# A change to a kernel

A Trainium2 kernel in Tile. Each change is traced through the code before it is run; then its result is given, and at the end why.

## The inputs

From the reference program:

~~~python
D_MODEL = 2048
BATCH = 1
SEQ = 256
DEPTH = 1
HEAD_DIM = 64
N_MIX_HEADS = D_MODEL // HEAD_DIM
A_HEADS = 3 * N_MIX_HEADS // 8
B_GROUPS = N_MIX_HEADS // 4
C_HEADS = N_MIX_HEADS - A_HEADS - B_GROUPS
A_WIDTH = A_HEADS * HEAD_DIM
B_WIDTH = B_GROUPS * HEAD_DIM
C_WIDTH = C_HEADS * HEAD_DIM
D_MIX = A_WIDTH + B_WIDTH + C_WIDTH
DILATED_PATTERNS = ((128, 1), (512, 4), (2048, 16))
BLOCK = 128
REL_BUCKETS = 32
REL_MAX_DISTANCE = 2048
CHUNK = 128
W_LORA = 64
A_LORA = 64
G_LORA = 256
C_LORA = W_LORA + A_LORA + G_LORA
C_IN_COLS = 3 * C_WIDTH + C_LORA
RWKV_GN_EPS = 64e-5
MEM_TOKENS = 256
MEM_HEADS = 4
MEM_HEAD_DIM = 128
MEM_INNER = MEM_HEADS * MEM_HEAD_DIM
D_FF = 5632
CONV_WIDTH = 3
IN_COLS = 3 * A_WIDTH + 2 * B_WIDTH + C_IN_COLS
NORM_EPS = 1e-6
NEG_INF = -1e30
DEPTH_2 = 2
HEAD_DIM_2 = 128
WINDOW = 128
RMS_EPS = 1e-6
NEG_INF_2 = -1e30
SWA_HEADS = 8
SWA_KV_HEADS = 2
SWA_WIDTH = SWA_HEADS * HEAD_DIM_2
SWA_KV_WIDTH = SWA_KV_HEADS * HEAD_DIM_2
def setup_inputs(seed=0):
    out = dict(first_inputs(seed))
    for name, value in second_inputs(seed + 1).items():
        if name != "x":
            out[name + "_2"] = value
    return out
def setup_inputs(seed=0):
    import zlib
    import numpy as np
    out = dict(_drawn_inputs(seed))
    spreads = {}
    factors = {'rwkv_a0': 3.366,
     'rwkv_k_k': 8.0,
     'rwkv_ln_bias': 8.0,
     'ffn_conv_b': 7.701,
     'norm_g_2': 8.0,
     'swa_sink_2': 8.0,
     'mla_q_norm_2': 8.0,
     'mla_w_uq_2': 3.237,
     'mla_kv_norm_2': 8.0,
     'diff_lambda_2': 2.766,
     'diff_subln_2': 8.0,
     'final_norm_2': 2.865}
    for name, (base, spread) in spreads.items():
        noise = np.random.default_rng([zlib.crc32(name.encode()), seed]).standard_normal(out[name].shape)
        drawn = base * np.exp(spread * noise) if base else spread * noise
        out[name] = jnp.asarray(drawn.astype(out[name].dtype))
    for name, factor in factors.items():
        out[name] = (out[name] * factor).astype(out[name].dtype)
    return out
~~~

## The kernel

This version passes the check below. Parts that the changes do not touch are left out, as marked.

~~~python
import math
from contextlib import ExitStack
import numpy as np
import concourse.bass as bass
import concourse.tile as tile
from concourse import mybir
F32 = mybir.dt.float32
F32R = mybir.dt.float32r
I32 = mybir.dt.int32
AF = mybir.ActivationFunctionType
ALU = mybir.AluOpType
AX = mybir.AxisListType
PSUM = bass.MemoryType.PSUM
# ... lines 14 to 83 left out
def pack(W, chunks, name):
# ... lines 85 to 92 left out
    return np.ascontiguousarray(np.concatenate(out))
GC = {}
_o = 0
for _n, _w in (("mem", 16), ("g0", 16), ("g2", 16), ("g4", 16), ("n0", 16), ("n1", 16), ("og", 16),
# ... lines 97 to 99 left out
GCW = _o
def consts():
    c = {}
    i = np.arange(128)
    ident = np.eye(128, dtype=np.float32)
    le = (i[:, None] <= i[None, :])
    lt = (i[:, None] < i[None, :])
    cumm = np.where(le, -0.5 * EM5, 0.5 * EM5).astype(np.float32)
    bi, bj = i[:, None], i[None, :]
    bm = [(bi // b == bj // b) for b in (16, 32)]
    off = [(bi // (2 * b) == bj // (2 * b)) & (bi % (2 * b) >= b) & (bj % (2 * b) < b) for b in (16, 32)]
# ... lines 111 to 117 stand in the diff
    scaled = np.log(np.maximum(d, 1) / half) / np.log(2048 / half)
    large = np.minimum(half + (scaled * (32 - half)).astype(np.int32), 31)
    bucket = np.where(d < half, d, large)
    oh = np.zeros((32, 256), np.float32)
    oh[bucket, np.arange(256)] = 1.0
    c["conehot"] = oh
    cnt = (d <= 128).astype(np.int64) + (d % 4 == 0) + (d % 16 == 0)
    lnc = np.full((12, 384), NEG, np.float32)
    lnc[:, :256] = np.where(cnt > 0, np.log(np.maximum(cnt, 1)), NEG).astype(np.float32)
    c["clnc"] = lnc
    inv = (np.float32(10000.0) ** (-np.arange(0, 64, 2, dtype=np.float32) / np.float32(64))).astype(np.float32)
    c["cinv"] = inv.reshape(1, 32)
    return c
def prep(inp):
    g = lambda k: np.asarray(inp[k])
    a = {}
    x, mem = g("x")[0], g("mem")[0]
    fm = lambda z: np.ascontiguousarray(z.reshape(256, 16, 128).transpose(2, 1, 0))
    a["xT"], a["x"], a["memT"] = fm(x), np.ascontiguousarray(x), fm(mem)
    sg, ng = g("sandwich_gains")[0], g("norm_g_2")
    qn, kn = g("mla_q_norm_2"), g("mla_kv_norm_2")
    og = np.concatenate([g("attn_out_gain")[0], g("sgu_out_gain")[0], np.ones(768, np.float32)])
    col = lambda v: v.reshape(-1, 128).T
    a["gcol"] = np.ascontiguousarray(np.concatenate(
        [col(v) for v in (g("mem_src_gain")[0], sg[0], sg[2], sg[4], ng[0], ng[1], og, qn[0], qn[1], kn[0], kn[1])], axis=1))
    a["grow"] = np.ascontiguousarray(np.stack([sg[1], sg[3], sg[5], g("final_norm_2")]))
# ... lines 144 to 160 left out
    a["mu"] = np.ascontiguousarray(np.concatenate([mu[[j - C0 for j in c]] for c in C_CHUNKS]))
    a["rrow"] = np.ascontiguousarray(np.stack([
        g("rwkv_k_k")[0], g("rwkv_k_a")[0], g("rwkv_r_k")[0].reshape(768), g("rwkv_ln_gain")[0], g("rwkv_ln_bias")[0]]))
    a["wup"] = np.ascontiguousarray(np.concatenate([g("rwkv_w_up")[0], g("rwkv_w0")[0][None]], axis=0))
    a["aup"] = np.ascontiguousarray(np.concatenate([g("rwkv_a_up")[0], g("rwkv_a0")[0][None]], axis=0))
    a["gup"] = np.ascontiguousarray(g("rwkv_g_up")[0].reshape(2, 128, 768).transpose(1, 0, 2))
    a["relb"] = np.ascontiguousarray(g("rel_bias_table"))
    a["sgw"] = np.ascontiguousarray(g("sgu_w")[0].transpose(2, 0, 1))
    a["sgb"] = np.ascontiguousarray(g("sgu_b")[0].T)
    a["sgn"] = np.ascontiguousarray(g("sgu_norm_gain"))
    cw, cb = g("ffn_conv_w")[0], g("ffn_conv_b")[0]
    a["conv"] = np.ascontiguousarray(np.stack([cw[0], cw[1], cw[2], cb]).reshape(4, 88, 128).transpose(2, 1, 0))
    a["pos"] = np.ascontiguousarray(g("positions_2").reshape(1, 256))
    a["sink"] = np.ascontiguousarray(g("swa_sink_2"))
    a["lamp"] = np.ascontiguousarray(g("diff_lambda_2").reshape(2, 256))
    a["subln"] = np.ascontiguousarray(g("diff_subln_2"))
    a.update(consts())
    return a
class Builder:
    def __init__(self, tc, A, out, dbg=None, upto=99):
        self.tc, self.nc, self.A, self.out = tc, tc.nc, A, out
        self.dbg = dbg or {}
        self.upto = upto
        self.flip = 0
        self.wn = 0
        self.pshare = 0
        self.order = None
# ... lines 188 to 193 stand in the diff
        if side:
            kw["side"] = side
        return self.tc.tile_pool(name=name, bufs=bufs, reuse_waits="tile", **kw)
    def dump(self, name, ap):
        if name in self.dbg:
            self.nc.sync.dma_start(self.dbg[name], ap)
    def mark(self, s):
        self.dbg["_m"].append((s, self.nc.next_id())) if "_m" in self.dbg else None
    def bank(self, tag=None):
# ... lines 203 to 209 stand in the diff
        return (self.smp if tag == "sm" else self.sm8).tile([128, 16], F32, tag=tag, name="rs")[:, :w]
    def copy(self, out, in_, eng=None):
        if eng is None:
            self.flip ^= 1
            eng = "a" if self.flip else "v"
        if eng == "a":
# ... lines 216 to 218 left out
    def split(self, h, l, src, eng=None):
        self.nc.scalar.copy(h, src)
        (eng or self.nc.vector).tensor_tensor(out=l, in0=src, in1=h.bitcast(F32), op=ALU.subtract)
    def rsqrt(self, y, h, al=None):
# ... lines 223 to 226 left out
        nc.vector.tensor_scalar(out=t.bitcast(I32), in0=h.bitcast(I32), scalar1=1, scalar2=None, op0=ALU.logical_shift_right)
        nc.vector.tensor_scalar(out=y.bitcast(I32), in0=t.bitcast(I32), scalar1=-1.0, scalar2=float(0x5F3759DF - 2 ** 22 - 2 ** 31), op0=ALU.mult, op1=ALU.add)
# ... lines 229 to 252 left out
    def wload(self, name, ci, gi):
        off, kn, n = woff(name, ci, gi)
        def ring(tag, dt, bufs):
            b2 = self.wbufs2[0 if tag == "wr" else 1]
            i = self.wcount[tag] = self.wcount[tag] + 1
            two = b2 and i * b2 % (bufs + b2) < b2
            return (self.wp2 if two else self.wp).tile([128, 1024], dt, tag=tag, name=tag, bufs=b2 if two else bufs)[:, :kn * n]
        r = ring("wr", F32, 3)
        self.nc.sync.dma_start(r, self.A[name][off:off + 128 * kn * n].rearrange("(p f) -> p f", p=128))
        h, l = ring("wh", F32R, 3), ring("wl", F32R, 3)
        self.wn += 1
        self.split(h, l, r, self.nc.gpsimd if self.wn % 10 < self.pshare else None)
        v = lambda z: z.rearrange("p (k n) -> p k n", k=kn)
        return v(h), v(l)
    def mm3(self, ps, xh, xl, wh, wl, first, last):
        mm = self.nc.tensor.matmul
        mm(ps, xh, wh, start=first, stop=False)
        mm(ps, xh, wl, start=False, stop=False)
        mm(ps, xl, wh, start=False, stop=last)
    def gemm(self, name, chunks, xs, evac, lag=0, pre=None):
        kt, ns, g = WSPEC[name]
        gs = gran(kt, g)
        G = len(gs)
        for ci in chunks:
            self.mark((name, ci))
            n = ns[ci]
            lg = min(lag, G) if ci == chunks[-1] else 0
            ps = [self.ps_acc.tile([128, 512], F32, tag="acc", name="acc")[:, :n] for _ in range(2)]
            order = []
            for i in range(G + lg):
                if i < G:
                    order.append((0, i))
                if i >= lg:
                    order.append((1, i - lg))
            w = {}
            for t, gi in order:
# ... lines 289 to 297 left out
                if gi == G - 1:
# ... lines 299 to 310 left out
    def gcol(self, name):
        o, w = GC[name]
        return self.gc[:, o:o + w]
    def put_T(self, hT, t, k0, src, gain=None, tag=None):
# ... lines 315 to 317 left out
        while i < n:
            g, s = (k0 + i) // 4, (k0 + i) % 4
            m = min(n - i, 4 - s)
            ps = self.bank(tag).rearrange("p (k n) -> p k n", k=4)[:, :m]
            for j in range(m):
                nc.tensor.transpose(ps[:, j], src[:, 128 * (i + j):128 * (i + j) + 128], self.ident)
            h, l = self.hT_tile(hT, t, g)
            if gain is None:
                self.split(h[:, s:s + m], l[:, s:s + m], ps)
            else:
                for j in range(m):
                    gc = gain[:, k0 + i + j:k0 + i + j + 1]
                    nc.scalar.activation(h[:, s + j], ps[:, j], AF.Copy, scale=gc)
                    nc.vector.scalar_tensor_tensor(out=l[:, s + j], in0=ps[:, j], scalar=gc, in1=h[:, s + j].bitcast(F32), op0=ALU.mult, op1=ALU.subtract)
            i += m
    def ssq(self, acc, src, j=None):
        j = self.junk(src) if j is None else j
        self.nc.scalar.activation(j, src, AF.Square, accum_out=acc)
    def junk(self, src):
        return self.tmpp.tile([128, 512], F32, tag="junk", name="junk", bufs=1)[:, :src.shape[1]]
    def col_squares(self, acc, f, pool):
        sq = pool.tile([128, 2, 256], F32, tag="sq" if acc else "sqs", name="sq", bufs=1)
        self.nc.scalar.activation(sq, f, AF.Square)
        if acc:
            self.nc.gpsimd.tensor_tensor(out=acc[0], in0=acc[0], in1=sq, op=ALU.add)
        else:
            acc.append(sq)
    def col_rstd(self, acc):
        ps = self.bank()[:, :2]
        for t in range(2):
            for k in range(2):
                self.nc.tensor.matmul(ps[:, t:t + 1], acc[0][:, k, 128 * t:128 * t + 128], self.one, start=k == 0, stop=k == 1)
        r = self.rstd(ps, D)
        return [r[:, t:t + 1] for t in range(2)]
    def resid(self, t, y, ssy, gain, hT):
        nc = self.nc
        self.mark(('resid', t))
# ... lines 355 to 363 left out
    def run(self):
        nc, tc, A = self.nc, self.tc, self.A
        with ExitStack() as st:
            self.st = st
            E = st.enter_context
            cst = E(self.pool("cst"))
            self.wp = E(self.pool("wp"))
# ... lines 371 to 377 stand in the diff
            self.drp = E(self.pool("dr", 1, DRAM))
            self.gc = cst.tile([128, GCW], F32, name="gc")
            nc.scalar.dma_start(self.gc, A["gcol"])
            one = self.one = cst.tile([128, 1], F32, name="one")
            nc.vector.memset(one, 1.0)
            nc.scalar.copy(one, one)
            self.ident = cst.tile([128, 128], F32, name="ident")
# ... lines 385 to 392 left out
def mixer(B):
    nc, tc, A = B.nc, B.tc, B.A
    mm, tr = nc.tensor.matmul, nc.tensor.transpose
    stt, tt, ts = nc.vector.scalar_tensor_tensor, nc.vector.tensor_tensor, nc.vector.tensor_scalar
    ptt = nc.gpsimd.tensor_tensor
    dr = B.drp
    o_d = dr.tile([2, 128, D], F32, name="od")
    vec_d = dr.tile([12, 384], F32, name="vecd")
    toe_d = dr.tile([12, 128 * 385], F32, name="toed")
# ... lines 402 to 407 stand in the diff
    def A_(tag, shape, bufs=1, name=None):
        return pa.tile([128] + shape, F32, tag=tag, name=name or tag, bufs=bufs)
    def B_(tag, shape, bufs=1, name=None):
        return pb.tile([128] + shape, F32, tag=tag, name=name or tag, bufs=bufs)
# ... lines 412 to 425 stand in the diff
    rs = []
    def ev_c(ci, t, ps):
        n = cns[ci]
        tag = {2: "v01", 5: "v2"}.get(ci, "rk")
        z = A_("rk", [512], 4)[:, :n] if tag == "rk" else B_(tag, [n], 2)
# ... lines 431 to 434 left out
        if t == 0:
            nc.gpsimd.memset(zs[0:1], 0.0)
            off = sum(cns[:ci])
            mub = A_("mub", [512])[:, :n]
            nc.sync.dma_start(mub, A["mu"][off:off + n].unsqueeze(0).to_broadcast([128, n]))
# ... lines 440 to 443 left out
    def mix(ci):
        B.mark(('mix', ci))
# ... lines 446 to 451 left out
    def lora(t):
        B.mark(('lora', t))
        lo = zc[0, t]
        l = A_("sa", [512], 2, "lt")[:, :384]
        nc.scalar.activation(l[:, :64], lo[:, :64], AF.Tanh)
        nc.scalar.activation(l[:, 128:384], lo[:, 128:384], AF.Sigmoid)
        nc.gpsimd.tensor_copy(l[:, 64:128], lo[:, 64:128])
        b = B.bank()
        tr(b[:64, 0:128], l[:, 0:64], B.ident)
        tr(b[:64, 128:256], l[:, 64:128], B.ident)
        tr(b[:, 256:384], l[:, 128:256], B.ident)
        tr(b[:, 384:512], l[:, 256:384], B.ident)
# ... lines 464 to 468 left out
    U = {}
    H4 = [128, 4, 64]
    def hb(ap):
        return ap.unsqueeze(2).to_broadcast(H4)
# ... lines 473 to 475 left out
    def unit_consts(g):
        c = A_("rows", [3, 256])
        nc.scalar.dma_start(c, A["rrow"][:3, 256 * g:256 * g + 256].unsqueeze(0).to_broadcast([128, 3, 256]))
        ln = B_("ln", [2, 256], 2)
        nc.scalar.dma_start(ln, A["rrow"][3:, 256 * g:256 * g + 256].unsqueeze(0).to_broadcast([128, 2, 256]))
        wa = A_("wa", [2, 256])[:65]
        nc.scalar.dma_start(wa[:, 0], A["wup"][:, 256 * g:256 * g + 256])
        nc.scalar.dma_start(wa[:, 1], A["aup"][:, 256 * g:256 * g + 256])
        wg = A_("wg", [2, 256])
        nc.scalar.dma_start(wg, A["gup"][:, :, 256 * g:256 * g + 256])
        rows[g] = (c, wa, wg, ln)
    def pre(t, g):
        B.mark(('pre', t, g))
        u = U[t, g] = {}
        c, wa, wg, _ = rows[g]
        rkz = zc[{0: 1, 1: 3, 2: 4}[g], t]
# ... lines 492 to 509 stand in the diff
        eX = A_("e", [256], 5, "eX")
        stt(out=eX, in0=sw, scalar=EM5, in1=b[:, :256], op0=ALU.mult, op1=ALU.add)
# ... lines 512 to 518 stand in the diff
        nc.vector.tensor_copy(hc, bs[:, :2])
        u["hc"] = hc
        kk = A_("kk", [256])
        tt(out=kk, in0=k, in1=c[:, 0], op=ALU.mult)
        sq = A_("sq", [256])
        nc.scalar.activation(sq, kk, AF.Square)
# ... lines 525 to 530 left out
        tt(out=h4(kk), in0=h4(kk), in1=hb(rc), op=ALU.mult)
        t1 = A_("t1", [256])
        stt(out=t1, in0=a, scalar=1.0, in1=c[:, 1], op0=ALU.subtract, op1=ALU.mult)
        stt(out=k, in0=t1, scalar=1.0, in1=k, op0=ALU.add, op1=ALU.mult)
        tt(out=a, in0=kk, in1=a, op=ALU.mult)
# ... lines 536 to 538 left out
        u["bo"] = B.sm8.tile([128, 16], F32, tag="bo", name="bo")[:, :4]
        nc.vector.tensor_reduce(out=u["bo"], in_=h4(sq), axis=AX.X, op=ALU.add)
        tt(out=eP, in0=r, in1=eP, op=ALU.mult)
        stt(out=eX, in0=kk, scalar=-1.0, in1=eX, op0=ALU.mult, op1=ALU.mult)
        be = (B_("bk", [256], 4, "be") if t == 0 else A_("e", [256], 5, "be"))
        ka = (B_("bk", [256], 4, "ka") if t == 0 else A_("e", [256], 5, "ka"))
# ... lines 545 to 551 stand in the diff
            tr(b1[:, 256 * p + 128:256 * p + 256], eP[:, s], B.ident)
            tr(b2[:, 256 * p:256 * p + 128], be[:, s], B.ident)
            tr(b2[:, 256 * p + 128:256 * p + 256], ka[:, s], B.ident)
        u["art"] = B_(f"art{t}", [2, 256], 1 + t)
        u["bkt"] = B_(f"bkt{t}", [2, 256])
# ... lines 557 to 574 stand in the diff
        for t in range(2):
            for h in range(4):
                s = gd[g][t]
                nc.sync.dma_start(X[32 * t + 8 * h:32 * t + 8 * h + 8].rearrange("p (i j) -> p i j", i=16),
                                  bass.AP(tensor=s.tensor, offset=s.offset + 128 * h, ap=[[16 * 512 + 16, 8], [512, 16], [1, 16]]))
        W = B_("MX", [512], 1)[:64]
        M = B_("M16", [64])[:64]
        def at(a, off, dims):
            return bass.AP(tensor=a.tensor, offset=a.offset + off, ap=[a.ap[0]] + dims)
# ... lines 584 to 605 left out
    def inv(g):
        B.mark(('inv', g))
        def spread(x, n, m, out):
            tt(out=out.rearrange("p h (b j) -> p h b j", j=n), in0=x.unsqueeze(2).to_broadcast([128, 4, 128 // n, n]),
               in1=m.rearrange("p (b j) -> p b j", j=n).unsqueeze(1).to_broadcast([128, 4, 128 // n, n]), op=ALU.mult)
            return out
        def comp(n):
            return B_("cT", [4, 64], 6)[:, :, :n]
        v4 = lambda b, n, o=0: b[:, 4 * n * o:4 * n * (o + 1)].rearrange("p (h j) -> p h j", h=4)
        X, T, TT = [None, None], [None, None], [None, None]
        for t in range(2):
            s = ud[g][t]
# ... lines 618 to 639 stand in the diff
                for h in range(4):
                    mm(Q[:, h], MX[:, h], TT[t][:, h], start=True, stop=True)
                T2, TT2 = comp(2 * n), comp(2 * n)
                nc.scalar.activation(T2[:, :, n:], T[t], AF.Copy, scale=lower[li])
                nc.scalar.activation(TT2[:, :, :n], TT[t], AF.Copy, scale=upper[li])
                stt(out=T2[:, :, :n], in0=T[t], scalar=upper[li], in1=P, op0=ALU.mult, op1=ALU.add)
                stt(out=TT2[:, :, n:], in0=TT[t], scalar=lower[li], in1=Q, op0=ALU.mult, op1=ALU.add)
                T[t], TT[t] = T2, TT2
                if li == 0:
# ... lines 649 to 665 stand in the diff
    def chain(t, g):
# ... lines 667 to 679 stand in the diff
        B.copy(rhs, b[:, :256])
        b = B.bank()
        for h in range(4):
            mm(b[:, 64 * h:64 * h + 64], TT[:, h], rhs[:, 64 * h:64 * h + 64], start=True, stop=True)
        sa = B_("ch", [256], 3, "sav")
        B.copy(sa, b[:, :256])
        if t == 0:
            b = B.bank()
            for h in range(4):
                p, e = h // 2, 64 * (h % 2)
                o = b[e:e + 64, 64 * p:64 * p + 64]
                s = slice(64 * h, 64 * h + 64)
                mm(o, u["be"][:, s], sa[:, s], start=True, stop=False)
                mm(o, u["ka"][:, s], v[:, s], start=False, stop=True)
            ex = B.sm(2)
            tt(out=ex, in0=U[0, g]["hc"], in1=U[1, g]["hc"], op=ALU.add)
            nc.scalar.activation(ex, ex, AF.Exp)
            S = u["S"] = B_("S", [4, 64], 2)
            nc.gpsimd.memset(S, 0.0)
            for e in range(2):
                r = slice(64 * e, 64 * e + 64)
                tt(out=S[r, e::2], in0=b[r, :128].rearrange("p (a n) -> p a n", a=2),
                   in1=ex[r].unsqueeze(2).to_broadcast([64, 2, 64]), op=ALU.mult)
        b = B.bank()
        for h in range(4):
# ... lines 705 to 712 stand in the diff
        nc.scalar.copy(y, b[:, :256])
        m = B.sm(4)
        nc.vector.tensor_reduce(out=m, in_=h4(y), axis=AX.X, op=ALU.add)
        ts(out=m, in0=m, scalar1=-1.0 / 64, scalar2=None, op0=ALU.mult)
        tt(out=h4(y), in0=h4(y), in1=hb(m), op=ALU.add)
        q = B_("yq", [256], 2)
# ... lines 719 to 722 left out
        tt(out=h4(y), in0=h4(y), in1=hb(r), op=ALU.mult)
        q = B_("yq", [256], 2)
        ptt(out=h4(q), in0=h4(v), in1=hb(u["bo"]), op=ALU.mult)
        ptt(out=q, in0=q, in1=ln[:, 1], op=ALU.add)
        tt(out=y, in0=y, in1=ln[:, 0], op=ALU.mult)
        tt(out=y, in0=y, in1=q, op=ALU.add)
        tt(out=y, in0=y, in1=u["g"], op=ALU.mult)
        nc.sync.dma_start(o_d[t, :, 1280 + 256 * g:1536 + 256 * g], y)
        if t == 1:
            B.dump(f"oc{g}", y)
    def rwkv_pre(g):
        unit_consts(g)
        for t in range(2):
# ... lines 736 to 746 stand in the diff
    asm = lambda w: B.sm8.tile([128, 16], F32, tag="asm", name="asm")[:, :w]
    def ev_a(ci, t, ps):
        if ci in (1, 4):
            nh = 8 if ci == 1 else 4
            v = C_(f"va{ci}", [nh, 65], 2)
            nc.scalar.activation(v[:, :, :64], ps.rearrange("p (h d) -> p h d", d=64), AF.Copy, scale=rs[t])
# ... lines 753 to 759 left out
        for j in range(4):
            tr(b[:, 128 * j:128 * j + 128], z[:, 128 * j:128 * j + 128], B.ident)
# ... lines 762 to 765 left out
    def attn(g):
        B.mark(('attn', g))
        for e in range(2):
            bias = C_("bias", [2, 256])
            s = toe_d[4 * g + e:4 * g + e + 1, 127:383]
            nc.scalar.dma_start(bias, bass.AP(tensor=s.tensor, offset=s.offset, ap=[[384, 128], [2 * 128 * 385, 2], [1, 256]]))
            r = slice(64 * e, 64 * e + 64)
            for t in range(2):
# ... lines 774 to 777 left out
                for i in range(2):
                    for kt in range(nk):
                        mm(b[:, i, 128 * kt:128 * kt + 128], qkT[t, g][r, i], qkT[kt, g][r, 2 + i], start=True, stop=True)
# ... lines 781 to 787 left out
                for kt in range(nk):
                    for i in range(2):
                        tr(b[:, 256 * kt + 128 * i:256 * kt + 128 * i + 128], P[:, i, 128 * kt:128 * kt + 128], B.ident)
# ... lines 791 to 793 left out
                for i in range(2):
                    for kt in range(nk):
                        mm(b[:, i], PT[:, kt, i], va[kt, g][:, 2 * i + e], start=kt == 0, stop=kt == nk - 1)
                rc = asm(2)
                nc.vector.reciprocal(out=rc.unsqueeze(2), in_=b[:, :, 64:65])
                o = C_("oa", [2, 64], 2)
                tt(out=o, in0=b[:, :, :64], in1=rc.unsqueeze(2).to_broadcast([128, 2, 64]), op=ALU.mult)
# ... lines 801 to 803 left out
                nc.sync.dma_start(bass.AP(tensor=s.tensor, offset=s.offset, ap=[[D, 128], [128, 2], [1, 64]]), o)
    u_t, g_t = {}, {}
    def sgu(t):
        B.mark(('sgu', t))
# ... lines 808 to 817 left out
        tt(out=g, in0=g, in1=sgn, op=ALU.mult)
        b = abank()
        for h in range(8):
            mm(b[:, 64 * h:64 * h + 64], wc[:, h, :], g[:, 64 * h:64 * h + 64], start=True, stop=True)
        tt(out=g.rearrange("p (h d) -> p h d", h=8), in0=b.rearrange("p (h d) -> p h d", h=8),
           in1=sgb.unsqueeze(2).to_broadcast([128, 8, 64]), op=ALU.add)
        tt(out=g, in0=g, in1=u_t[t], op=ALU.mult)
# ... lines 825 to 831 left out
    def ev_b(ci, t, ps):
        z = gp.tile([128, 512], F32, tag="su" if ci == 0 else "sg", name="sz", bufs=2)
# ... lines 834 to 840 left out
    def load_x(ci, gi):
        f = xp0.tile([128, 2, 256], F32, tag="xf", name="xf")
        k = slice(2 * gi, 2 * gi + 2)
        nc.sync.dma_start(f, A["xT"][:, k, :])
        fg = xp0.tile([128, 2, 256], F32, tag="xg", name="xg")
        tt(out=fg, in0=f, in1=g0[:, k].unsqueeze(2).to_broadcast([128, 2, 256]), op=ALU.mult)
        for t in range(2):
            h, l = B.hT_tile(hT, t, gi // 2)
            i = 2 * (gi % 2)
            B.split(h[:, i:i + 2], l[:, i:i + 2], fg[:, :, 128 * t:128 * t + 128])
        B.col_squares(xst, f, xp0)
    def ev_c0(ci, t, ps):
        if not rs:
            rs.extend(B.col_rstd(xst))
            nc.sync.dma_start(B.ident, A["ident"])
            nc.sync.dma_start(cmat, A["cmat"])
# ... lines 857 to 865 stand in the diff
    lora(1)
    B.gemm("w_c", [1], xs, ev_c)
    mix(1)
    xq.close()
    gq = ExitStack()
    gp = gq.enter_context(B.pool("sgu"))
    wc = gp.tile([128, 8, 128], F32, name="wc")
    sgb = gp.tile([128, 8], F32, name="sgb")
    sgn = gp.tile([128, 512], F32, name="sgn")
    def setup_b():
# ... lines 876 to 882 stand in the diff
        nc.scalar.dma_start(relb, A["relb"])
        nc.scalar.dma_start(oneh, A["conehot"])
        nc.scalar.dma_start(lnc, A["clnc"])
        b = abank()
        mm(b[:12, :256], relb, oneh, start=True, stop=True)
        tt(out=lnc[:, :256], in0=b[:12, :256], in1=lnc[:, :256], op=ALU.add)
        nc.sync.dma_start(vec_d, lnc)
        nc.sync.dma_start(bass.AP(tensor=toe_d.tensor, offset=toe_d.offset, ap=[[128 * 385, 12], [385, 128], [1, 384]]),
                          vec_d.unsqueeze(1).to_broadcast([12, 128, 384]))
    pc = None
    def C_(tag, shape, bufs=1, name=None):
        nonlocal pc
        if pc is None:
            gq.close()
            pc = E(B.pool("at"))
        return pc.tile([128] + shape, F32, tag=tag, name=name or tag, bufs=bufs)
    def gc(*cs):
        for c in cs:
            B.gemm("w_c", [c], xs, ev_c)
            mix(c)
    def ga(*cs):
# ... lines 904 to 916 stand in the diff
    B.xpool = B.st.enter_context(B.pool("xp", side="right"))
    B.wp2 = B.st.enter_context(B.pool("w2", side="right"))
    B.wbufs2 = B.wb2
    B.tmpp = B.st.enter_context(B.pool("tmp", 2, side="right"))
    md = ExitStack()
    p1 = md.enter_context(B.pool("md1", 1, side="right"))
    B.xr = [B.xpool.tile([128, D], F32, name=f"x{t}") for t in range(2)]
    for t in range(2):
        nc.scalar.dma_start(B.xr[t], A["x"][128 * t:128 * t + 128, :])
    kT = p1.tile([128, 4, 256], F32, name="kT")
    vM = p1.tile([128, 2, 512], F32, name="vM")
    ys = [p1.tile([128, D], F32, name=f"y{t}") for t in range(2)]
    ss = [p1.tile([128, 4], F32, name=f"ss{t}") for t in range(2)]
    oT = B.new_hT(hp2)
    ogc = B.gcol("og")
    for c in (3, 4, 0, 1, 2, 5, 6, 7):
        for t in range(2):
# ... lines 934 to 941 left out
            B.put_T(oT, t, 2 * c, ol, ogc if c < 5 else None, "sa" if c < 7 else "sd")
    def gbc(i):
        def f(ci):
            g = p1.tile([128, 512], F32, tag=f"gbc{ci % 2}", name="gbc")
            nc.scalar.dma_start(g, A["grow"][i:i + 1, 512 * ci:512 * ci + 512].to_broadcast([128, 512]))
# ... lines 947 to 963 left out
    B.gemm("w_o", [0, 1, 2, 3], B.xs(oT), post(0, B.gcol("g2"), hT2, rs2, "x1"), lag=B.lag)
    ow.close()
    p2 = md.enter_context(B.pool("md2", 2))
# ... lines 967 to 971 left out
    for g in range(4):
        nc.sync.dma_start(memf[g], A["memT"][:, 4 * g:4 * g + 4, :])
        for k in range(0, 4, 2):
            B.col_squares(mst, memf[g][:, k:k + 2], p2)
        nc.gpsimd.tensor_tensor(out=memf[g], in0=memf[g], in1=gm[:, 4 * g:4 * g + 4].unsqueeze(2).to_broadcast([128, 4, 256]), op=ALU.mult)
    rsm = B.col_rstd(mst)
    cur = {}
    def prep_m(ci, gi):
        h = m3.tile([128, 2, 256], F32R, tag="mh", name="mh")
        l = m3.tile([128, 2, 256], F32R, tag="ml", name="ml")
        B.split(h, l, memf[gi // 2][:, 2 * (gi % 2):2 * (gi % 2) + 2])
# ... lines 983 to 987 left out
    def ev_mkv(ci, t, ps):
        if ci == 0:
            z = p2.tile([128, 512], F32, tag="z", name="mkz")
            nc.scalar.activation(z, ps, AF.Copy, scale=rsm[t])
            b = B.bank()
            for h in range(4):
                tr(b[:, 128 * h:128 * h + 128], z[:, 128 * h:128 * h + 128], B.ident)
            B.copy(kT[:, :, 128 * t:128 * t + 128], q4(b))
# ... lines 996 to 999 left out
    def ev_q(ci, t, ps):
        B.mark(('cross', t))
        z = p2.tile([128, 512], F32, tag="z", name="z")
        r = B.scaled(rs2[t], 128.0 ** -0.5)
        nc.scalar.activation(z, ps, AF.Copy, scale=r)
        b = B.bank()
        for h in range(4):
            tr(b[:, 128 * h:128 * h + 128], z[:, 128 * h:128 * h + 128], B.ident)
        qT = p2.tile([128, 4, 128], F32, tag="qT", name="qT")
        B.copy(qT, q4(b))
        P = p2.tile([128, 4, 256], F32, tag="P", name="P")
        nm, den = B.sm(4), B.sm(4)
        for h2 in range(2):
            b = B.bank().rearrange("p (h n) -> p h n", h=2)
            for e in range(2):
                mm(b[:, e], qT[:, 2 * h2 + e], kT[:, 2 * h2 + e], start=True, stop=True)
# ... lines 1016 to 1024 left out
        for kt in range(2):
            b = B.bank()
            for h in range(4):
                tr(b[:, 128 * h:128 * h + 128], P[:, h, 128 * kt:128 * kt + 128], B.ident)
            pt = p2.tile([128, 4, 128], F32, tag="PT", name="PT")
            B.copy(pt, q4(b))
            PT.append(pt)
        b = q4(B.bank())
        for h in range(4):
            for kt in range(2):
                mm(b[:, h], vM[:, kt, 128 * h:128 * h + 128], PT[kt][:, h], start=kt == 0, stop=kt == 1)
        h_, l_ = B.hT_tile(hO, t, 0)
        B.split(h_, l_, b)
    B.gemm("w_q", [0], B.xs(hT2), ev_q, lag=B.lag)
    B.hT4 = B.new_hT()
    B.rs4 = [None, None]
    B.gemm("w_mo", [0, 1, 2, 3], B.xs(hO), post(1, B.gcol("g4"), B.hT4, B.rs4, "x2"), lag=B.lag)
    md.close()
def ffn(B):
    nc, tc, A = B.nc, B.tc, B.A
    mm, tr = nc.tensor.matmul, nc.tensor.transpose
    with ExitStack() as st:
        E = st.enter_context
        p1 = E(B.pool("ff1", 1))
        act = p1.tile([128, 44, 256], F32, name="act")
        cw = p1.tile([128, 88, 4], F32, name="cw")
        nc.scalar.dma_start(cw, A["conv"])
        u3 = E(B.pool("up3", 3))
        c4 = E(B.pool("up4", 4))
        ax = E(B.pool("ax", 3))
        y1 = E(B.pool("fy", 1))
        us = {}
        def ev(ci, t, ps):
# ... lines 1058 to 1065 left out
            for jp in range(2):
                b = B.bank().rearrange("p (j n) -> p j n", j=2)
                for j in range(2):
                    for tt in range(2):
                        f = 256 * jp + 128 * j
                        tr(b[:, j, 128 * tt:128 * tt + 128], us[tt][:, f:f + 128], B.ident)
# ... lines 1072 to 1089 left out
        def prep_x(ci, gi):
            h = ax.tile([128, 2, 256], F32R, tag="ah", name="ah")
            l = ax.tile([128, 2, 256], F32R, tag="al", name="al")
            B.split(h, l, act[:, 2 * gi:2 * gi + 2])
# ... lines 1094 to 1098 left out
        B.hTl = B.new_hT()
        B.rsl = [None, None]
        def ev2(ci, t, ps):
            B.ssq(ss[t][:, ci:ci + 1], ps)
            c = slice(512 * ci, 512 * ci + 512)
            if t == 0:
                gr[ci] = y1.tile([128, 512], F32, tag="gbc5", name="gbc5", bufs=2)
                nc.scalar.dma_start(gr[ci], A["grow"][2:3, c].to_broadcast([128, 512]))
# ... lines 1107 to 1112 left out
def layer_setup(B):
    nc, A = B.nc, B.A
    stt, tt, ts = nc.vector.scalar_tensor_tensor, nc.vector.tensor_tensor, nc.vector.tensor_scalar
    p0 = B.st.enter_context(B.pool("ly0", 1, side="right"))
    dst = [p0.tile([128, 256], F32, name=f"dst{t}") for t in range(2)]
    dstm = [p0.tile([128, 256], F32, name=f"dstm{t}") for t in range(2)]
    trig = [p0.tile([128, 2, 32], F32, name=f"trig{t}") for t in range(2)]
    nsink = p0.tile([128, 16], F32, name="nsink")
    sink = p0.tile([128, 16], F32, name="sink")
    lam = p0.tile([128, 2], F32, name="lam")
    subl = p0.tile([128, 2, 128], F32, name="subl")
    lam_init = [0.8 - 0.6 * math.exp(-0.3 * l) for l in range(2)]
    with ExitStack() as su:
        s1 = su.enter_context(B.pool("set1", 1))
        posk = s1.tile([128, 256], I32, name="posk")
        posq = s1.tile([128, 2], I32, name="posq")
        nc.scalar.dma_start(posk, A["pos"].to_broadcast([128, 256]))
        nc.scalar.dma_start(posq, A["pos"].rearrange("o (t p) -> p (o t)", p=128), allow_slow_non_contiguous=True)
        inv = s1.tile([128, 32], F32, name="inv")
        nc.scalar.dma_start(inv, A["cinv"].to_broadcast([128, 32]))
        nc.scalar.dma_start(sink, A["sink"].rearrange("l h -> (l h)").unsqueeze(0).to_broadcast([128, 16]))
        ts(out=nsink, in0=sink, scalar1=-1.0, scalar2=None, op0=ALU.mult)
        nc.scalar.dma_start(subl, A["subln"].unsqueeze(0).to_broadcast([128, 2, 128]))
        lp = s1.tile([128, 2, 2, 2, 64], F32, name="lp")
        nc.scalar.dma_start(lp.rearrange("p a b c d -> p (a b c d)"), A["lamp"].rearrange("l n -> (l n)").unsqueeze(0).to_broadcast([128, 512]))
        pr = s1.tile([128, 4, 64], F32, name="pr")
        tt(out=pr.rearrange("p (a b) d -> p a b d", a=2), in0=lp[:, :, :, 0], in1=lp[:, :, :, 1], op=ALU.mult)
# ... lines 1140 to 1145 left out
        nq = s1.tile([128, 2], I32, name="nq")
# ... lines 1147 to 1151 left out
        C2 = 507.0 / 2 ** 18
        C3 = rem - C2
        MAGIC = 12582912.0
        for t in range(2):
            kd = s1.tile([128, 256], I32, tag="kd", name="kd")
            tt(out=kd, in0=posk, in1=nq[:, t:t + 1].to_broadcast([128, 256]), op=ALU.add)
# ... lines 1158 to 1164 left out
            ts(out=ang, in0=inv, scalar1=posf[:, t:t + 1], scalar2=None, op0=ALU.mult)
            for i, sh in ((0, 0.25), (1, 0.0)):
# ... lines 1167 to 1172 left out
                stt(out=q, in0=k, scalar=-C2, in1=q, op0=ALU.mult, op1=ALU.add)
                stt(out=q, in0=k, scalar=-C3, in1=q, op0=ALU.mult, op1=ALU.add)
# ... lines 1175 to 1178 left out
    B.ly = (dstm, dst, trig, sink, nsink, lam, subl, lam_init)
def layers(B):
    dstm, dst, trig, sink, nsink, lam, subl, lam_init = B.ly
    with ExitStack() as st:
        E = st.enter_context
        p1 = E(B.pool("ly1", 1))
        p2 = E(B.pool("ly2", 2))
        p3 = E(B.pool("ly3", 3))
        p4 = E(B.pool("ly4", 4))
        p8 = E(B.pool("ly8", 8))
        hT, rs = B.hTl, B.rsl
        for l in range(2):
            hT, rs = layer(B, l, hT, rs, p1, p2, p3, p4, p8, dstm, dst, trig, sink, nsink, lam, subl, lam_init[l])
def layer(B, l, hT, rs, p1, p2, p3, p4, p8, dstm, dst, trig, sink, nsink, lam, subl, lam_init):
    nc, A = B.nc, B.A
    mm, tr = nc.tensor.matmul, nc.tensor.transpose
    stt, tt, ts = nc.vector.scalar_tensor_tensor, nc.vector.tensor_tensor, nc.vector.tensor_scalar
# ... lines 1196 to 1198 left out
    b2 = lambda b: b.rearrange("p (h n) -> p h n", h=2)
    tk = lambda t: slice(128 * t, 128 * t + 128)
    def transposes(src, blocks):
        b = B.bank()
        for i, j in enumerate(blocks):
            tr(b[:, 128 * i:128 * i + 128], src[:, 128 * j:128 * j + 128], B.ident)
        return b
    cqh = p1.tile([128, 3, 256], F32R, tag="cqh", name="cqh")
    cql = p1.tile([128, 3, 256], F32R, tag="cql", name="cql")
    ckh = p1.tile([128, 2, 256], F32R, tag="ckh", name="ckh")
    ckl = p1.tile([128, 2, 256], F32R, tag="ckl", name="ckl")
    rp = [p1.tile([128, 5, 64], F32, tag=f"rp{t}", name="rp") for t in range(2)]
    def lat(z, n, t, gain, H, L, f):
        B.mark(('lat', t))
# ... lines 1213 to 1219 left out
        tt(out=tmp, in0=b, in1=gain.unsqueeze(2).to_broadcast([128, nk, 128]), op=ALU.mult)
        B.split(H[:, :, tk(t)], L[:, :, tk(t)], tmp)
    def ev0(ci, t, ps):
        z = p2.tile([128, 512], F32, tag="z", name="z")
# ... lines 1224 to 1232 left out
    akT = p1.tile([128, 2, 256], F32, tag="akT", name="akT")
    aV = [p1.tile([128, 256], F32, tag=f"aV{t}", name="aV") for t in range(2)]
    def ev_akv(ci, t, ps):
        z = p2.tile([128, 512], F32, tag="z", name="z")
# ... lines 1237 to 1241 left out
    qnT = p1.tile([128, 4, 256], F32, tag="qnT", name="qnT")
    knT = p1.tile([128, 4, 256], F32, tag="knT", name="knT")
    qrT = [p1.tile([128, 2, 128], F32, tag=f"qrT{t}", name="qrT") for t in range(2)]
    krT = p1.tile([128, 256], F32, tag="krT", name="krT")
    vM = [p2.tile([128, 512], F32, tag="V", name="vM") for t in range(2)]
    wq = [B.wload(f"w_uqn{l}", 0, g) for g in range(2)]
    for h2 in range(2):
        b = b2(B.bank())
# ... lines 1250 to 1256 left out
    for t in range(2):
        b = B.bank()
# ... lines 1259 to 1262 left out
    for h2 in range(2):
        b = b2(B.bank())
# ... lines 1265 to 1270 left out
    for t in range(2):
        b = B.bank()
# ... lines 1273 to 1275 left out
    for t in range(2):
        ro = p2.tile([128, 6, 64], F32, tag="ro", name="ro")
        tm = p2.tile([128, 5, 32], F32, tag="rtm", name="rtm")
        cosb = trig[t][:, 0].unsqueeze(1).to_broadcast([128, 5, 32])
        sinb = trig[t][:, 1].unsqueeze(1).to_broadcast([128, 5, 32])
        x1, x2 = rp[t][:, :, :32], rp[t][:, :, 32:]
        tt(out=ro[:, :5, :32], in0=x1, in1=cosb, op=ALU.mult)
        tt(out=tm, in0=x2, in1=sinb, op=ALU.mult)
        tt(out=ro[:, :5, :32], in0=ro[:, :5, :32], in1=tm, op=ALU.subtract)
        tt(out=ro[:, :5, 32:], in0=x1, in1=sinb, op=ALU.mult)
        tt(out=tm, in0=x2, in1=cosb, op=ALU.mult)
        tt(out=ro[:, :5, 32:], in0=ro[:, :5, 32:], in1=tm, op=ALU.add)
# ... lines 1288 to 1291 left out
    def pv(P, t, vs):
        PT = []
        for kt in range(2):
            b = B.bank()
            for h in range(4):
                tr(b[:, tk(h)], P[:, h, tk(kt)], B.ident)
# ... lines 1298 to 1300 left out
        b = b4(B.bank())
        for h in range(4):
            for kt in range(2):
                mm(b[:, h], PT[kt][:, h], vs(kt, h), start=kt == 0, stop=kt == 1)
        return b
    osec = {}
    def mla(t):
        B.mark(('mla', t))
        P = p2.tile([128, 4, 256], F32, tag="P", name="P")
        nm, den = B.sm(4), B.sm(4)
        for e in range(2):
            b = b2(B.bank())
            r = slice(64 * e, 64 * e + 64)
            for p in range(2):
                h = 2 * p + e
                mm(b[:, p], qnT[:, h, tk(t)], knT[:, h], start=True, stop=False)
                mm(b[:, p], qrT[t][r, p], krT[r], start=False, stop=True)
# ... lines 1318 to 1325 left out
        tt(out=b4(o), in0=b, in1=rc.unsqueeze(2).to_broadcast([128, 4, 128]), op=ALU.mult)
        osec[t, 2] = o
    aqT = {}
    def ev_aq(ci, t, ps):
        z = p2.tile([128, 512], F32, tag="z", name="z")
# ... lines 1331 to 1354 left out
        tt(out=es, in0=nm, in1=sink[:, 8 * l + 4 * c:8 * l + 4 * c + 4], op=ALU.add)
        nc.scalar.activation(es, es, AF.Exp)
        tt(out=den, in0=den, in1=es, op=ALU.add)
# ... lines 1358 to 1361 left out
        tt(out=b4(o), in0=b, in1=rc.unsqueeze(2).to_broadcast([128, 4, 128]), op=ALU.mult)
# ... lines 1363 to 1388 left out
    def diff(t):
# ... lines 1390 to 1392 left out
        for h2 in range(2):
            bs = [b2(B.bank()) for _ in range(2)]
# ... lines 1395 to 1426 left out
        tt(out=b4(o), in0=b4(o), in1=r.unsqueeze(2).to_broadcast([128, 4, 128]), op=ALU.mult)
        tt(out=b4(o), in0=b4(o), in1=subl[:, l].unsqueeze(1).to_broadcast([128, 4, 128]), op=ALU.mult)
# ... lines 1429 to 1440 left out
        tt(out=o, in0=o, in1=g, op=ALU.mult)
# ... lines 1442 to 1452 left out
        tt(out=x, in0=ps, in1=x, op=ALU.add)
# ... lines 1454 to 1488 left out
~~~

## The check

Each version is built for the chip and then run in the instruction-level simulator with its race detector on. The run must end, and the outputs must be finite and agree with the reference within bounds. A version can fail by a data race, a semaphore race, a deadlock, NaN or inf, wrong values, a read of memory that it has not written, or a refusal by the build. The simulator fills memory that was never written with NaN and refuses most reads of bytes that still belong to an earlier tile. Tile gives a tile its slot at its first write; tiles of one tag take their slots in the order in which the code first writes them, while other ready work may be reordered; a deadlock over slots is found when the kernel is built. The race detector takes semaphore waits and drains, with what follows from them, as order. Queue order serves between TensorE's matmuls and transposes, except in the row-tile case below; on another engine it does not order a compute instruction's write after an earlier compute instruction's read, whatever the distance. It also counts as data races, when nothing orders them, two engines on one PSUM bank and 32-partition quadrant, reads included; two matmuls from different row tiles of one tiling mode into one bank and quadrant; and two Pool instructions in which different Q7 cores both read or both write the same 16 partitions, the cores being counted from each operand's start partition. A wait on an engine's compute instruction covers its earlier compute instructions. Most reads of SBUF or PSUM bytes last written under another tensor's name are refused, padding included.

## Change 1, to the kernel above

~~~diff
--- before.py
+++ after.py
@@ -111,7 +111,7 @@
     half = [bi % (2 * b) < b for b in (16, 32)]
     c["ident"] = ident
     c["cmat"] = np.ascontiguousarray(np.concatenate(
-        [z.astype(np.float32) for z in [cumm] + bm + off + [z.T for z in off] + [lt, le, bi % 16 == bj[:, :16]] +
+        [z.astype(np.float32) for z in [cumm] + bm + off + [z.T for z in off] + [le, lt, le, bi % 16 == bj[:, :16]] +
          half + [~z for z in half]], axis=1))
     d = 255 - np.arange(256)
     half = 16
@@ -188,6 +188,8 @@
         self.wbufs2 = (0, 0)
         self.wb2 = (0, 1)
         self.lag = 2
+        self.prio = {}
+        self.psb = {"acc": 2, "sd": 2, "sa": 2, "sp": 2}
         self.wcount = {"wr": 0, "wh": 0, "wl": 0}
     def pool(self, name, bufs=1, space=None, side=None):
         kw = {} if space is None else {"space": space}
@@ -203,7 +205,7 @@
         if tag is None:
             tag = self.pscyc[self.psn % len(self.pscyc)]
             self.psn += 1
-        return self.ps_sd.tile([128, 512], F32, tag=tag, name=tag, bufs={"sd": 3, "sa": 2}[tag])
+        return self.ps_sd.tile([128, 512], F32, tag=tag, name=tag, bufs=self.psb[tag])
     def sm(self, w=4):
         return self.smp.tile([128, 16], F32, tag="sm", name="sm")[:, :w]
     def rtile(self, tag, w):
@@ -371,7 +373,7 @@
             self.hp = E(self.pool("hp", 8))
             self.smp = E(self.pool("sm", 20))
             self.sm8 = E(self.pool("sm8", 8))
-            self.ps_acc = E(self.pool("acc", 3, PSUM))
+            self.ps_acc = E(self.pool("acc", self.psb["acc"], PSUM))
             self.ps_sd = E(self.pool("sd", 1, PSUM))
             self.pscyc = ("sd",)
             self.psn = 0
@@ -402,6 +404,7 @@
     gd = [dr.tile([2, 128, 512], F32, name=f"gd{g}") for g in range(NG)]
     ud = [dr.tile([2, 4 * 2048], F32, name=f"ud{g}") for g in range(NG)]
     abank = lambda: B.bank("sa")
+    pbank = lambda: B.bank("sp")
     rw = ExitStack()
     E = rw.enter_context
     pa, pb = E(B.pool("rwa")), E(B.pool("rwb"))
@@ -412,14 +415,14 @@
     hT = B.new_hT()
     xs = B.xs(hT)
     g0 = B.gcol("g0")
-    cmat = B_("cmat", [9 * 128 + 20])
+    cmat = B_("cmat", [10 * 128 + 20])
     cm = lambda i, n=1: cmat[:, 128 * i:128 * (i + n)]
-    msk = cm(7, 2)
-    rep16 = cmat[:, 9 * 128:9 * 128 + 16]
-    upper = [cmat[:, 9 * 128 + 16 + i:9 * 128 + 17 + i] for i in range(2)]
-    lower = [cmat[:, 9 * 128 + 18 + i:9 * 128 + 19 + i] for i in range(2)]
-    gmask = msk.bitcast(I32).unsqueeze(1).to_broadcast([128, 2, 256])
-    Gs = [B_(f"G{i}", [4, 4, 128]) for i in range(2)]
+    rep16 = cmat[:, 10 * 128:10 * 128 + 16]
+    upper = [cmat[:, 10 * 128 + 16 + i:10 * 128 + 17 + i] for i in range(2)]
+    lower = [cmat[:, 10 * 128 + 18 + i:10 * 128 + 19 + i] for i in range(2)]
+    amask, bmask = cm(8).bitcast(I32), cm(7, 3).bitcast(I32)
+    GA = [B_(f"GA{t}", [4, 128]) for t in range(2)]
+    GB = [B_(f"GB{t}", [4, 3, 128]) for t in range(2)]
     hv = B_("hv", [1])
     cns = WSPEC["w_c"][1]
     zc = {}
@@ -492,18 +495,18 @@
         r, k = rkz[:, :256], rkz[:, 256:512]
         v = zc[2, t][:, 256 * g:256 * g + 256] if g < 2 else zc[5, t]
         u["v"] = v
-        b = B.bank()
+        b = pbank()
         mm(b[:, :256], lT[t][:, 0], wa[:, 0], start=True, stop=True)
         mm(b[:, 256:], lT[t][:, 1], wa[:, 1], start=True, stop=True)
         sa = A_("sa", [512], 2)
         nc.scalar.activation(sa, b, AF.Sigmoid)
         sw, a = sa[:, :256], sa[:, 256:]
-        b = B.bank()
+        b = pbank()
         mm(b[:, :256], gT[t][:, 0], wg[:, 0], start=True, stop=False)
         mm(b[:, :256], gT[t][:, 1], wg[:, 1], start=False, stop=True)
         u["g"] = B_("gS", [256], 4)
         nc.scalar.copy(u["g"], b[:, :256])
-        b = B.bank()
+        b = pbank()
         mm(b[:, :256], cm(0), sw, start=True, stop=True)
         eP = A_("e", [256], 5, "eP")
         eN = A_("e", [256], 5, "eN")
@@ -512,7 +515,7 @@
         nc.scalar.activation(eP, b[:, :256], AF.Exp)
         nc.scalar.activation(eN, b[:, :256], AF.Exp, scale=-1.0)
         nc.scalar.activation(eX, eX, AF.Exp)
-        bs = B.bank()
+        bs = pbank()
         for p in range(2):
             mm(bs[:, p:p + 1], sw[:, 128 * p:128 * p + 128], hv, start=True, stop=True)
         hc = B.sm8.tile([128, 16], F32, tag="hc", name="hc")[:, :2]
@@ -545,7 +548,7 @@
         tt(out=be, in0=a, in1=eN, op=ALU.mult)
         tt(out=ka, in0=k, in1=eN, op=ALU.mult)
         u["be"], u["ka"] = be, ka
-        b1, b2 = B.bank(), B.bank()
+        b1, b2 = pbank(), pbank()
         for p in range(2):
             s = slice(128 * p, 128 * p + 128)
             tr(b1[:, 256 * p:256 * p + 128], eX[:, s], B.ident)
@@ -557,18 +560,24 @@
         nc.scalar.copy(u["art"], b1.rearrange("p (a n) -> p a n", a=2))
         nc.vector.tensor_copy(u["bkt"], b2.rearrange("p (a n) -> p a n", a=2))
     q4 = lambda b: b.rearrange("p (h n) -> p h n", h=4)
-    def gram(t, g):
-        B.mark(('gram', t, g))
-        u = U[t, g]
-        G = u["G"] = Gs[t]
-        art, bkt = u["art"], u["bkt"]
+    def gram_a(t, g):
+        B.mark(('gram_a', t, g))
+        art, bkt = U[t, g]["art"], U[t, g]["bkt"]
+        b = pbank()
         for h in range(4):
-            p, e = h // 2, 64 * (h % 2)
-            b = B.bank()
-            mm(b[:, :256], bkt[e:e + 64, p, :128], art[e:e + 64, p], start=True, stop=True)
-            mm(b[:, 256:], bkt[e:e + 64, p, 128:], art[e:e + 64, p], start=True, stop=True)
-            nc.vector.copy_predicated(G[:, h].rearrange("p (a c) n -> p a (c n)", a=2), gmask, b.rearrange("p (a n) -> p a n", a=2))
-        nc.sync.dma_start(gd[g][t].rearrange("p (h n) -> p h n", h=4), G[:, :, 0, :])
+            p, r = h // 2, slice(64 * (h % 2), 64 * (h % 2) + 64)
+            mm(b[:, 128 * h:128 * h + 128], bkt[r, p, :128], art[r, p, :128], start=True, stop=True)
+        nc.vector.copy_predicated(GA[t], amask.unsqueeze(1).to_broadcast([128, 4, 128]), q4(b))
+        nc.sync.dma_start(gd[g][t].rearrange("p (h n) -> p h n", h=4), GA[t])
+    def gram_b(t, g):
+        B.mark(('gram_b', t, g))
+        art, bkt = U[t, g]["art"], U[t, g]["bkt"]
+        for h in range(4):
+            p, r = h // 2, slice(64 * (h % 2), 64 * (h % 2) + 64)
+            b = B.bank()[:, :384]
+            mm(b[:, :128], bkt[r, p, :128], art[r, p, 128:], start=True, stop=True)
+            mm(b[:, 128:], bkt[r, p, 128:], art[r, p], start=True, stop=True)
+            nc.vector.copy_predicated(GB[t][:, h].rearrange("p a n -> p (a n)"), bmask, b)
     def base16(g):
         B.mark(('base16', g))
         X = B_("X16", [256])[:64]
@@ -618,22 +627,21 @@
             T[t], TT[t] = comp(16), comp(16)
             nc.sync.dma_start(TT[t], bass.AP(tensor=s.tensor, offset=s.offset, ap=[[16, 128], [2048, 4], [1, 16]]))
             X[t] = spread(TT[t], 16, cm(1), B_("X", [4, 128], 2))
-            b = v4(B.bank(), 16)
+            b = v4(pbank(), 16)
             for h in range(4):
                 mm(b[:, h], X[t][:, h], rep16, start=True, stop=True)
             nc.scalar.copy(T[t], b)
         for li, n in enumerate((16, 32)):
             for t in range(2):
-                G = U[t, g]["G"]
                 Gm = B_("Gm", [4, 128], 2)
-                nc.gpsimd.tensor_tensor(out=Gm, in0=G[:, :, 0], in1=cm(5 + li).unsqueeze(1).to_broadcast([128, 4, 128]), op=ALU.mult)
-                b = v4(B.bank(), n)
+                nc.gpsimd.tensor_tensor(out=Gm, in0=GA[t], in1=cm(5 + li).unsqueeze(1).to_broadcast([128, 4, 128]), op=ALU.mult)
+                b = v4(pbank(), n)
                 for h in range(4):
                     mm(b[:, h], Gm[:, h], T[t][:, h], start=True, stop=True)
                 M = comp(n)
                 nc.scalar.copy(M, b)
                 MX = spread(b, n, cm(3 + li), q4(B_("MX", [512], 1)))
-                b = B.bank()
+                b = pbank()
                 P, Q = v4(b, n), v4(b, n, 1)
                 for h in range(4):
                     mm(P[:, h], X[t][:, h], M[:, h], start=True, stop=True)
@@ -649,17 +657,16 @@
                     X[t] = spread(TT2, 32, cm(2), B_("X", [4, 128], 2))
         lo, hi = slice(0, 64), slice(64, 128)
         for t in range(2):
-            G = U[t, g]["G"]
             F = U[t, g]["TT"] = B_("TF", [4, 128], 2)
             nc.gpsimd.tensor_copy(F[lo, :, lo], TT[t][lo])
             nc.gpsimd.tensor_copy(F[hi, :, hi], TT[t][hi])
             nc.gpsimd.memset(F[hi, :, lo], 0.0)
-            b = v4(B.bank(), 64)
+            b = v4(pbank(), 64)
             for h in range(4):
-                mm(b[:, h], G[lo, h, 0], T[t][lo, h], start=True, stop=True)
+                mm(b[:, h], GA[t][lo, h], T[t][lo, h], start=True, stop=True)
             M = comp(64)
             nc.scalar.copy(M[hi], b[hi])
-            b = v4(B.bank(), 64)
+            b = v4(pbank(), 64)
             for h in range(4):
                 mm(b[lo, h], M[hi, h], TT[t][hi, h], start=True, stop=True)
             nc.scalar.copy(F[lo, :, hi], b[lo])
@@ -667,13 +674,13 @@
         B.mark(('chain', t, g))
         u = U[t, g]
         ln = rows[g][3]
-        G, TT, v, art = u["G"], u["TT"], u["v"], u["art"]
+        G, TT, v, art = GB[t], u["TT"], u["v"], u["art"]
         S = U[0, g].get("S")
         b = B.bank()
         for h in range(4):
             p = h // 2
             o = b[:, 64 * h:64 * h + 64]
-            mm(o, G[:, h, 2], v[:, 64 * h:64 * h + 64], start=True, stop=t == 0)
+            mm(o, G[:, h, 1], v[:, 64 * h:64 * h + 64], start=True, stop=t == 0)
             if t:
                 mm(o, art[:, p, :128], S[:, h], start=False, stop=True)
         rhs = B_("ch", [256], 3, "rhs")
@@ -705,8 +712,8 @@
             p = h // 2
             o = b[:, 64 * h:64 * h + 64]
             s = slice(64 * h, 64 * h + 64)
-            mm(o, G[:, h, 1], sa[:, s], start=True, stop=False)
-            mm(o, G[:, h, 3], v[:, s], start=False, stop=t == 0)
+            mm(o, G[:, h, 0], sa[:, s], start=True, stop=False)
+            mm(o, G[:, h, 2], v[:, s], start=False, stop=t == 0)
             if t:
                 mm(o, art[:, p, 128:], S[:, h], start=False, stop=True)
         y = B_("y", [256], 2)
@@ -736,11 +743,11 @@
             pre(t, g)
     def rwkv_gram(g):
         for t in range(2):
-            gram(t, g)
+            gram_a(t, g)
         base16(g)
-    def rwkv_out(g):
-        inv(g)
+    def rwkv_chain(g):
         for t in range(2):
+            gram_b(t, g)
             chain(t, g)
     qkT, va = {}, {}
     ssa = [B.sm8.tile([128, 16], F32, tag="rs", name="ssa")[:, :6] for _ in range(2)]
@@ -857,9 +864,9 @@
         ev_c(ci, t, ps)
     B.gemm("w_c", [0], xs, ev_c0, pre=load_x)
     B.pshare = 5
-    for G in Gs:
-        nc.gpsimd.memset(G, 0.0)
-        nc.gpsimd.tensor_copy(G[:, :, 0, :], B.ident.unsqueeze(1).to_broadcast([128, 4, 128]))
+    for t in range(2):
+        nc.gpsimd.memset(GB[t], 0.0)
+        nc.gpsimd.tensor_copy(GA[t], B.ident.unsqueeze(1).to_broadcast([128, 4, 128]))
     nc.vector.memset(hv, -0.5 * EM5)
     mix(0)
     lora(0)
@@ -876,7 +883,7 @@
         nc.scalar.dma_start(wc, A["sgw"])
         nc.scalar.dma_start(sgb, A["sgb"])
         nc.scalar.dma_start(sgn, A["sgn"].to_broadcast([128, 512]))
-        tt(out=wc, in0=wc, in1=msk[:, 128:].unsqueeze(1).to_broadcast([128, 8, 128]), op=ALU.mult)
+        tt(out=wc, in0=wc, in1=cm(7).unsqueeze(1).to_broadcast([128, 8, 128]), op=ALU.mult)
         relb = gp.tile([32, 12], F32, name="relb")
         oneh = gp.tile([32, 256], F32, name="oneh")
         lnc = gp.tile([12, 384], F32, name="lnc")
@@ -904,13 +911,14 @@
         B.gemm("w_a", cs, xs, ev_a)
     def gb(*cs):
         B.gemm("w_b", cs, xs, ev_b)
-    F = dict(C=gc, A=ga, B=gb, p=rwkv_pre, g=rwkv_gram, o=rwkv_out, t=attn, s=setup_b)
-    for w in (B.order or "C2 s p0 g0 C3 p1 o0 g1 B01 C45 p2 o1 g2 A01 t0 o2 A2 t1 A34 t2").split():
-        F[w[0]](*map(int, w[1:]))
+    F = dict(C=gc, A=ga, B=gb, p=rwkv_pre, g=rwkv_gram, i=inv, c=rwkv_chain, t=attn, s=setup_b)
+    for w in (B.order or "C2 s p0 g0 C3 p1 i0 g1 c0 B01 C45 p2 i1 g2 c1 A01 t0 i2 A2 t1 c2 A34 t2").split():
+        with tc.high_priority(offset=B.prio.get(w[0], 0)):
+            F[w[0]](*map(int, w[1:]))
     B.pshare = 0
     B.mark(('end', 0))
     rw.close()
-    B.pscyc = ("sd", "sa", "sd", "sa", "sd")
+    B.pscyc = ("sd", "sa", "sp")
     ow = ExitStack()
     hp2 = ow.enter_context(B.pool("hp2", 8))
     s2 = ow.enter_context(B.pool("ol", 2))
~~~

### Trace

1. Hunks in order.
 - `c["cmat"]`: blocks 7.. become le, lt, le, then the 16-wide `bi % 16` block and four columns.
 - `Builder`: new `prio`, `psb`; bank tags now "sd" 2, "sa" 2, "sp" 2; acc pool 3 to 2.
 - `pbank` added. `cmat` widens to 10*128+20; masks become `amask`, `bmask`; `Gs` is replaced by `GA[t]` and `GB[t]`.
 - `pre` and `inv` move from tag "sd" to "sp".
 - `gram` splits into `gram_a` (one bank, four heads) and `gram_b` (one bank per head).
 - `chain` indices move to 1, 0, 2. `rwkv_out` splits into `inv` and `rwkv_chain`.
 - The initial fill is split over GA and GB; `wc` uses `cm(7)`.
 - New order string, `tc.high_priority`, and a new `pscyc`.

2. Mask blocks. Index 0 is cumm, 1-2 bm, 3-4 off, 5-6 off transposed, 7 le, 8 lt, 9 le. `rep16` starts at 10*128, then two `half` columns and their two complements, so 20 extra columns match. `amask = cm(8)` is lt, as block 0 of the old G had. `bmask = cm(7, 3)` is le, lt, le. In `gram_b`, column block 0 is be against the second half of art (le); blocks 1 and 2 are ka against both halves (lt, le). `chain` uses 1 for the old 2, 0 for the old 1, and 2 for the old 3. The old `msk[:, 128:]` was le, and `cm(7)` is le. The values agree.

3. PSUM space. Before: 3 + 3 + 2 = 8 banks. After: 2 + 2 + 2 + 2 = 8. `gemm` needs two acc tiles at once and has two. `b1, b2 = pbank(), pbank()` needs two "sp" slots and has two. Space fits.

4. Initial bytes. `nc.gpsimd.memset(GB[t], 0.0)` covers all of GB, so elements that the predicate skips hold 0. GA is filled from `B.ident` over all four heads; lt excludes the diagonal, so the diagonal 1 and the zeros below it remain. Predicated operands: GA [128,4,128], mask broadcast [128,4,128], `q4(b)` [128,4,128]; GB `[:, h]` flattened is [128,384], `bmask` [128,384], `b` [128,384]. These are VectorE instructions with one PSUM tensor each, which is legal.

5. Slot order of bkt. `u["bkt"] = B_(f"bkt{t}", [2, 256])` has one slot, and the order is p0 g0 C3 p1 i0 g1 c0. Does p1's write of bkt block for ever, since `gram_b(t, 0)` in c0 still reads the g=0 tile?
 - `gram_b(0, 0)` needs only art, bkt, masks, GB[0] and an "sd" slot; nothing printed in p1, i0 or g1 uses "sd". It may be scheduled early and frees art0 and bkt0 for `pre(0, 1)`.
 - `pre(1, 1)` then stops at the bkt1 copy while holding one "sp" slot (b2). b1 goes to art1, which has two slots, and is freed. `inv(0)` uses its "sp" tiles one after another, so one slot is enough.
 - `chain(0, 0)` then runs, its tags ch, S, y, yq not being held by g1; `gram_b(1, 0)` follows, and bkt1 is freed.
 - The same pattern holds for p2 i1 g2 c1. Part of `base16` is left out; a "sd" bank inside it would close a cycle, but none is printed. On the printed lines it resolves.

6. GA reuse. i0 reads GA for g=0, then g1 rewrites it; i1 comes before g2. Tile orders the write after those reads. The last trip, c2, reads GB only.

7. `gram_a` in one bank. The lines are `b = pbank()` once, then for h = 0..3 `p, r = h // 2, slice(64 * (h % 2), 64 * (h % 2) + 64)` and `mm(b[:, 128 * h:128 * h + 128], bkt[r, p, :128], art[r, p, :128], start=True, stop=True)`.
 - h=0: operands on partitions 0-63, K=64, so the row tile at 0; output columns 0-127, all four quadrants.
 - h=1: operands on partitions 64-127, the row tile at 64; columns 128-255 of the same 2 KiB bank, all four quadrants.
 - h=2: row tile 0, columns 256-383. h=3: row tile 64, columns 384-511.
 Both tiles have the same size, 64 rows by 128 columns, so one tiling mode. Does TensorE queue order cover h=0 against h=1? The Trainium skill's PSUM page says different row tiles may not access one bank at the same time, that software must synchronise them, and that two such writes into one bank and quadrant were measured to raise the collision. Disjoint columns do not help, since the hazard is per bank and quadrant.

8. Does anything order the pair? Nothing sits between the four `mm` calls: there is no reader between h=0 and h=1, since the only consumer, `copy_predicated`, comes after h=3. Tile gives two TensorE instructions in one bank queue order only, and row tiles are the stated exception, to be met by giving each row tile its own PSUM tile. The removed `gram` did that with `b = B.bank()` inside the head loop, both its matmuls on the same `e:e + 64`. The pair is therefore unordered in `gram_a(0, 0)` and in every later call.

9. Other half-array matmuls. In `gram_b` the bank is taken per head and both matmuls use one `r`, so one row tile per bank. In `inv`, `GA[t][lo, h]` with `T[t][lo, h]` uses only rows 0-63 for its bank, and `M[hi, h]` with `TT[t][hi, h]` only rows 64-127. `attn` holds `r` fixed over a bank. `chain` contracts over 128 partitions. Only `gram_a` mixes row tiles.

10. Remaining. `B.prio.get(w[0], 0)` gives offset 0; the body of `high_priority` is not printed, so nothing is taken from it. The new `pscyc` separates consecutive banks by tag, so two held at once in `diff` land in different tags.

11. Weighing. Masks, indices, PSUM count and initial fill close, and the slot wait on bkt resolves on the printed lines, so a build-time deadlock remains only a small possibility. The `gram_a` conflict needs no particular schedule: h=0 and h=1 are neighbours with nothing to order them. The forecast is a data race, met first in `gram_a(0, 0)`, between TensorE writes from the row tiles at 0 and 64 into one "sp" bank.

Verdict before the run: it fails with a data race (chance of passing: 4 in 100).

### Result

The version failed with a data race.

~~~text
PsumBankConflict: PSUM bank conflict (core 0): PE WRITE(sp_944) and the earlier PE WRITE(sp_944) both use PSUM bank 6, partitions 0-31, and nothing orders them: the earlier instruction is PE instruction #329 and engine PE is only synchronized with PE instructions through #322. PSUM collision: two Tensor Engine matmuls from different row tiles (stationary operands at SBUF partitions 0 and 64, tiling mode 64x128) write the same PSUM bank quadrant (partitions 0-127 and 0-127) without ordering. The PE array runs different row tiles of one tiling mode concurrently; on trn2 this is NRT error 1004 (PSUM_COLLISION) at 4 or more fp32 columns per matmul and silently wrong sums at 1-2 columns.
Prior Instruction I-945 :  PE Matmult wait:S[Activation_49]>=74 out=[dt.float32@sp_944_set:[[512, 128], [1, 128]]] in=[dt.float32@art0_864_set:[[512, 64], [1, 128]], dt.float32@bkt0_865_set:[[512, 64], [1, 128]]] start_tensor_calc=True stop_tensor_calc=True tile_size=(64, 128) tile_position=(0, 0) 
Current Instruction I-946 :  PE Matmult out=[dt.float32@sp_944_set+128:[[512, 128], [1, 128]]] in=[dt.float32@art0_864_set+32768:[[512, 64], [1, 128]], dt.float32@bkt0_865_set+32768:[[512, 64], [1, 128]]] start_tensor_calc=True stop_tensor_calc=True tile_size=(64, 128) tile_position=(64, 0) 
~~~

## Trying a fix

Steps 7 and 8 found this fault: I-945 is head 0, row tile 0, and I-946 is head 1, row tile 64, both writing sp_944 in bank 6. The heads of each row tile need an "sp" tile of their own, with its own predicated copy.

~~~diff
--- before.py
+++ after.py
@@ -564,9 +564,10 @@
         B.mark(('gram_a', t, g))
         art, bkt = U[t, g]["art"], U[t, g]["bkt"]
-        b = pbank()
-        for h in range(4):
-            p, r = h // 2, slice(64 * (h % 2), 64 * (h % 2) + 64)
-            mm(b[:, 128 * h:128 * h + 128], bkt[r, p, :128], art[r, p, :128], start=True, stop=True)
-        nc.vector.copy_predicated(GA[t], amask.unsqueeze(1).to_broadcast([128, 4, 128]), q4(b))
+        for e in range(2):
+            r = slice(64 * e, 64 * e + 64)
+            b = pbank()[:, :256].rearrange("p (a n) -> p a n", a=2)
+            for p in range(2):
+                mm(b[:, p], bkt[r, p, :128], art[r, p, :128], start=True, stop=True)
+            nc.vector.copy_predicated(GA[t][:, e::2], amask.unsqueeze(1).to_broadcast([128, 2, 128]), b)
         nc.sync.dma_start(gd[g][t].rearrange("p (h n) -> p h n", h=4), GA[t])
     def gram_b(t, g):
~~~

Each bank now receives matmuls from one row tile, and head 2 * p + e lands in GA[t][:, e::2] at index p. Each "sp" tile is emptied by its own copy, so one free slot suffices even while pre(1, 1) holds b2; the total stays at eight banks. The remaining risks are a slot deadlock through left-out lines of base16 and a later fault that this early race hid, which leaves a pass likely. Chance of passing: 84 in 100.

The patched version passed the check.

The pass confirms that one "sp" tile per row tile removes the conflict, and that the two risks named in the forecast, a slot deadlock and a hidden later fault, did not appear; the patched version was not run on a chip. The patch cures the fault. It gives up the four-head bank: each `gram_a` call now fills half of two banks and makes two predicated copies. One bank per head, as in `gram_b`, is another possible form, not run here.

## Why change 1 failed

The rule that decides the case is that matmuls from different row tiles of one tiling mode must not write one PSUM bank and quadrant without ordering. It comes from the check's message and from the Trainium skill's PSUM page. Disjoint columns do not help, and TensorE queue order does not reach across row tiles of one tiling mode in one bank and quadrant.

Before the change, `gram` was protected by a `B.bank()` per head, with one `e` for both of its matmuls.

A chip would be harmed: at 128 columns per matmul, the page's measurement is error 1004.

The trace in hindsight. The forecast was right. Steps 7 and 8 decided it and hold: step 7 put heads 0 and 1 in row tiles 0 and 64 of one bank, and step 8 found no ordering between them.

Step 5's slot wait on `bkt1` is settled: the failing version was already built and simulated, so no slot cycle was found, although that step leaned on left-out parts of `base16`. Step 9's "Only `gram_a` mixes row tiles" covers printed lines alone, and its list leaves out `mla`, whose `krT[r]` matmuls keep one `r` per bank. The patched version's pass bears out the masks, the indices and the eight-bank count.

To carry over. When a change packs matmuls of less than full height into one PSUM tile, list each one's operand start partition and the quadrants that it writes. Matmuls from different row tiles of one tiling mode, such as half-height ones at 0 and 64, need a real ordering or must not share a bank and quadrant, even where their columns are disjoint.
